# A change to a kernel

A Trainium2 kernel in Tile. Each change is traced through the code before it is run; then its result is given, and at the end why.

## The inputs

From the reference program:

~~~python
D_MODEL = 1024
BATCH = 1
SEQ = 1024
DEPTH = 2
N_META = 16
D_MIX = 1024
FOURIER_HEADS = 4
FOURIER_HEAD_DIM = 64
D_FOURIER = FOURIER_HEADS * FOURIER_HEAD_DIM
POOL_WINDOWS = (2, 4, 8, 16)
N_POOL_GROUPS = 4
POOL_GROUP_DIM = 64
D_POOL = N_POOL_GROUPS * POOL_GROUP_DIM
MLA_HEADS = 4
QK_NOPE_DIM = 128
QK_ROPE_DIM = 64
V_HEAD_DIM = 128
D_ATTN = MLA_HEADS * V_HEAD_DIM
Q_LORA_RANK = 384
KV_LORA_RANK = 256
ROPE_THETA = 10000.0
QUERY_BLOCK = 128
NORM_EPS = 1e-6
IN_SIZES = (D_FOURIER, D_FOURIER, D_POOL, D_POOL, Q_LORA_RANK, KV_LORA_RANK, QK_ROPE_DIM, D_ATTN)
D_IN = 2 * D_FOURIER + 2 * D_POOL + Q_LORA_RANK + KV_LORA_RANK + QK_ROPE_DIM + D_ATTN
kernel_name = "hymba_fnet_pool_mla_encoder"
_drawn_inputs = setup_inputs
def setup_inputs(seed: int = 0) -> dict:
    key = jax.random.key(seed)
    ks = jax.random.split(key, 13)
    f32 = jnp.float32
    nrm = lambda k, shape, fan: jax.random.normal(k, shape, f32) * (fan ** -0.5)
    return {
        "x": jax.random.normal(ks[0], (BATCH, SEQ, D_MODEL), f32),
        "meta_tokens": jax.random.normal(ks[1], (N_META, D_MODEL), f32),
        "norm_w": 1.0 + 0.02 * jax.random.normal(ks[2], (DEPTH, D_MODEL), f32),
        "w_in": nrm(ks[3], (DEPTH, D_MODEL, D_IN), D_MODEL),
        "fourier_w": nrm(ks[4], (DEPTH, FOURIER_HEADS, FOURIER_HEAD_DIM, FOURIER_HEAD_DIM), FOURIER_HEAD_DIM),
        "pool_w": nrm(ks[5], (DEPTH, N_POOL_GROUPS, POOL_GROUP_DIM, POOL_GROUP_DIM), POOL_GROUP_DIM),
        "pool_scale": 1.0 + 0.02 * jax.random.normal(ks[6], (DEPTH, D_POOL), f32),
        "q_norm_w": 1.0 + 0.02 * jax.random.normal(ks[7], (DEPTH, Q_LORA_RANK), f32),
        "w_uq": nrm(ks[8], (DEPTH, Q_LORA_RANK, MLA_HEADS * (QK_NOPE_DIM + QK_ROPE_DIM)), Q_LORA_RANK),
        "kv_norm_w": 1.0 + 0.02 * jax.random.normal(ks[9], (DEPTH, KV_LORA_RANK), f32),
        "w_ukv": nrm(ks[10], (DEPTH, KV_LORA_RANK, MLA_HEADS * (QK_NOPE_DIM + V_HEAD_DIM)), KV_LORA_RANK),
        "w_out": nrm(ks[11], (DEPTH, D_MIX, D_MODEL), D_MIX),
        "final_norm_w": 1.0 + 0.02 * jax.random.normal(ks[12], (D_MODEL,), f32),
    }
def setup_inputs(seed=0):
    import zlib
    import numpy as np
    out = dict(_drawn_inputs(seed))
    spreads = {}
    factors = {'norm_w': 4.224,
     'pool_scale': 7.785,
     'q_norm_w': 8.0,
     'kv_norm_w': 8.0,
     'final_norm_w': 2.888}
    for name, (base, spread) in spreads.items():
        noise = np.random.default_rng([zlib.crc32(name.encode()), seed]).standard_normal(out[name].shape)
        drawn = base * np.exp(spread * noise) if base else spread * noise
        out[name] = __import__('jax').numpy.asarray(drawn.astype(out[name].dtype))
    for name, factor in factors.items():
        out[name] = (out[name] * factor).astype(out[name].dtype)
    return out
~~~

## The kernel

This version passes the check below. Parts that the changes do not touch are left out, as marked.

~~~python
import math
from contextlib import ExitStack
import concourse.bass as bass
import concourse.tile as tile
from concourse import mybir
from concourse.masks import make_identity
from concourse._compat import with_exitstack
F32 = mybir.dt.float32
F32R = mybir.dt.float32r
AF = mybir.ActivationFunctionType
ALU = mybir.AluOpType
AX = mybir.AxisListType
P = 128
L = 1040
META = 16
DEPTH = 2
D = 1024
KC = D // P
HEADS = 4
EPS = 1e-6
SCALE = 192.0 ** -0.5
NF = 262
COL = dict(f=0, fg=256, p=512, pg=768, cq=1024, ckv=1408, kr=1664, ag=1728)
FULL = [(0, 348), (348, 348), (696, 344)]
REAL = [(0, 512), (512, 512)]
V_NORM, V_PS, V_Q, V_KV, V_FIN = 0, 16, 20, 26, 30
NVEC = 38
def fp(ap):
    return ap.bitcast(F32)
@with_exitstack
def hymba_encoder(ctx: ExitStack, tc: tile.TileContext, ht, win, wkr, vecs, fw, pw, wuq, wuk, wuv,
                  wout, cos_t, sin_t, dft_t, feat_t, fix_t, out):
    nc = tc.nc
    ctr = [0]
    def nm(s):
        ctr[0] += 1
        return f"{s}_{ctr[0]}"
    const = ctx.enter_context(tc.tile_pool(name="const", bufs=1))
    sl_pool = ctx.enter_context(tc.tile_pool(name="slabs", bufs=NSLAB))
    w_pool = ctx.enter_context(tc.tile_pool(name="weights", bufs=7))
    k2_pool = ctx.enter_context(tc.tile_pool(name="mid", bufs=NMID))
    sm_pool = ctx.enter_context(tc.tile_pool(name="small", bufs=4))
    psum = ctx.enter_context(tc.tile_pool(name="psum", bufs=6, space=bass.MemoryType.PSUM))
    dram = ctx.enter_context(tc.tile_pool(name="scratch", bufs=1, space=bass.MemoryType.DRAM))
    def slab(name, dt=F32, shape=(P, 1056)):
        return sl_pool.tile(list(shape), dt, tag="slab", name=nm(name))
    def mid(name, shape, dt=F32R):
        return k2_pool.tile(list(shape), dt, tag="mid", name=nm(name))
    def small(name, shape, bufs=4):
        return sm_pool.tile(list(shape), F32, tag=name, name=nm(name), bufs=bufs)
    def bank(tag="mm"):
        return psum.tile([P, 512], F32, tag=tag, name=nm(tag), bufs=NMM if tag == "mm" else 8 - NMM)
    def mm(o, a, b, first, last):
        nc.tensor.matmul(o, a, b, start=first, stop=last)
    def mm3(o, wh, wl, xh, xl, first, last):
        mm(o, wh, xh, first, False)
        mm(o, wh, xl, False, False)
        mm(o, wl, xh, False, last)
    def hilo(hi, lo, src):
        nc.scalar.copy(hi, src)
        nc.vector.tensor_tensor(lo, src, fp(hi), ALU.subtract)
    wide = const.tile([P, 512], F32R, name="ones")
    nc.vector.memset(fp(wide), 1.0)
    ones = wide[:, 0:P]
    warm = bank("t")
    for _ in range(NWARM):
        mm(warm, ones, wide, True, True)
    del warm
    ident = const.tile([P, P], F32, name="ident")
    make_identity(nc, ident)
    vec = const.tile([P, NVEC], F32, name="vec")
    fix = const.tile([P, 2, 16], F32, name="fix")
    turn = const.tile([P, 2], F32, name="turn")
    iv = ident[:, 0:96].rearrange("p (a t c) -> p t a c", a=3, t=2)
    def col(base, i):
        return vec[:, base + i:base + i + 1]
    jobs = []
    for l in range(DEPTH):
        for name in ("ckv", "kr", "p", "pg", "f", "fg", "ag", "cq"):
            if name == "kr":
                for hf in range(2):
                    jobs.append(("kr", wkr[l, :, 4 * hf:4 * hf + 4, :], 4, 64))
                continue
            halves = [(t, hf) for t in range({"ag": 4, "cq": 3}.get(name, 2)) for hf in range(2)]
            if l == 0 and name == "ckv":
                halves = [(0, 0), (1, 0), (0, 1), (1, 1)]
            for t, hf in halves:
# ... lines 88 to 100 left out
    raw, split = {}, {}
    pos = [0, 0, 0]
    def w_load(upto):
        while pos[0] < min(upto, len(jobs)):
            kind, src, k, m = jobs[pos[0]]
            t = w_pool.tile([P, k, m], F32, tag="raw", name=nm("wraw"), bufs=3)
            nc.sync.dma_start(t, src)
            raw[pos[0]] = t
            pos[0] += 1
    def w_split(upto):
        while pos[1] < min(upto, len(jobs)):
            i = pos[1]
            kind, src, k, m = jobs[i]
            r = raw.pop(i)
            if kind == "kr":
                t = w_pool.tile([P, k, 2 * m], F32R, tag="whl", name=nm("whl"))
                hilo(t[:, :, 0:m], t[:, :, m:2 * m], r)
                split[i] = (t, None)
            elif kind == "pair":
                t = slab("wp", F32R, (P, 2, k, m))
                hilo(t[:, 0], t[:, 1], r)
                split[i] = (t[:, 0], t[:, 1])
            else:
                hi = w_pool.tile([P, k, m], F32R, tag="whl", name=nm("whi"))
                lo = w_pool.tile([P, k, m], F32R, tag="whl", name=nm("wlo"))
                hilo(hi, lo, r)
                split[i] = (hi, lo)
            pos[1] += 1
    def w_get():
        i = pos[2]
        ahead = i + 1
        while ahead < min(i + 3, len(jobs)) and jobs[ahead][0] != "pair":
            ahead += 1
        w_load(ahead)
        w_split(ahead)
        w_load(ahead + 2)
        pos[2] += 1
        return split.pop(i)
    def inv_rms(ssq, n, count, eps_row=None, alloc=None, mul=1.0, more=()):
        alloc = alloc or slab
        v, y, t = alloc("v"), alloc("y"), alloc("nt")
        if n > 512:
            sh, sl = alloc("sh", F32R), alloc("sl", F32R)
            hilo(sh[:, :n], sl[:, :n], ssq[:, :n])
        for c0, m in (FULL if n == L else REAL if n == L - META else [(0, n)]):
            b = bank("t")
            if n > 512:
                mm(b[:, :m], ones, sh[:, c0:c0 + m], True, False)
                mm(b[:, :m], ones, sl[:, c0:c0 + m], False, True)
            else:
                parts = [ssq] + list(more)
                for i, q in enumerate(parts):
                    mm(b[:, :m], fp(ones), q[:, c0:c0 + m], i == 0, i == len(parts) - 1)
            if eps_row is None:
                nc.vector.tensor_scalar(v[:, c0:c0 + m], b[:, :m], 1.0 / count, EPS, ALU.mult, ALU.add)
            else:
                nc.vector.scalar_tensor_tensor(v[:, c0:c0 + m], b[:, :m], 1.0 / count, eps_row[:, c0:c0 + m],
                                               ALU.mult, ALU.add)
        nc.scalar.activation(y[:, :n], v[:, :n], AF.Abs_reciprocal_sqrt)
        nc.scalar.activation(t[:, :n], y[:, :n], AF.Square)
        nc.vector.scalar_tensor_tensor(t[:, :n], t[:, :n], -0.5 * mul, v[:, :n], ALU.mult, ALU.mult)
        nc.vector.scalar_tensor_tensor(y[:, :n], t[:, :n], 1.5 * mul, y[:, :n], ALU.add, ALU.mult)
        return v, y
    def add_square(acc, x, n):
        q = slab("sq")
        nc.scalar.activation(q[:, :n], x[:, :n], AF.Square)
        if acc is None:
            return q
        nc.vector.tensor_tensor(acc[:, :n], acc[:, :n], q[:, :n], ALU.add)
        return acc
    def norm_in(l, k, hh, hl, h):
        w = col(V_NORM, 8 * l + k)
        nc.scalar.activation(hh, h, AF.Copy, scale=w)
        nc.vector.scalar_tensor_tensor(hl, h, w, fp(hh), ALU.mult, ALU.subtract)
    h1_d = dram.tile([KC, P, L], F32, name="h1_d")
    part_d = [dram.tile([KC, P, L], F32, name=f"part_d{l}") for l in range(DEPTH)]
    gate_d = [dram.tile([HEADS, P, L], F32, name=f"gate_d{l}") for l in range(DEPTH)]
# ... lines 178 to 180 left out
    for i in range(2):
        kind, src, k, m = jobs[i]
        first.append((src, w_pool.tile([P, k, m], F32, tag="raw", name=nm("wraw"), bufs=3),
                      w_pool.tile([P, k, m], F32R, tag="whl", name=nm("whi")),
                      w_pool.tile([P, k, m], F32R, tag="whl", name=nm("wlo"))))
    def first_load(i, ks):
        src, r, hi, lo = first[i]
        nc.sync.dma_start(r[:, ks], src[:, ks])
    def first_split(i, ks):
        src, r, hi, lo = first[i]
        hilo(hi[:, ks], lo[:, ks], r[:, ks])
    for k in range(KC):
        h = slab("h")
        if k == 0:
            first_load(0, slice(0, 1))
        for c0, n in (FULL if k == 0 else [(0, L)]):
            nc.sync.dma_start(h[:, c0:c0 + n], ht[k, :, c0:c0 + n])
            if k == 0 and c0 == 0:
                first_load(1, slice(0, 1))
        if k == 1:
            first_load(0, slice(1, 4))
            first_load(1, slice(1, 4))
            pos[0] = 2
        hs.append(h)
        if k == 3:
            w_load(3)
    for k in range(KC):
        hh, hl = slab("hh", F32R), slab("hl", F32R)
        if k == 0:
            first_split(0, slice(0, 1))
        for c0, n in (FULL if k == 0 else [(0, L)]):
            norm_in(0, k, hh[:, c0:c0 + n], hl[:, c0:c0 + n], hs[k][:, c0:c0 + n])
            if k == 0 and c0 == 0:
                first_split(1, slice(0, 1))
        HH.append((hh, hl))
        if k == 0:
            for src, r, hi, lo in first:
                nc.gpsimd.tensor_copy(hi[:, 1, 0:1], fp(hh[:, 1000:1001]))
            first_split(0, slice(1, 4))
            first_split(1, slice(1, 4))
            for i in range(2):
                split[i] = first[i][2:]
            pos[1] = 2
            del first
    for h in hs:
        ssq = add_square(ssq, h, L)
    hs = []
    nc.sync.dma_start(fix, fix_t)
    for l in range(DEPTH):
        off = 0 if l == 0 else META
        NQ = L - off
        CQ = FULL if l == 0 else REAL
        h_src = ht if l == 0 else h1_d
        def in_tile(chunks, o0, evac):
            bs = [bank() for _ in chunks]
            for hf in range(2):
                hi, lo = w_get()
                for (c0, n), b in zip(chunks, bs):
                    for kk in range(4):
# ... lines 240 to 245 left out
            for (c0, n), b in zip(chunks, bs):
                evac(b[:, :n], c0, n)
        def run(gen):
            for _ in gen:
                pass
        def raw_tile(chunks, o0):
            z = slab("z")
            return z, in_tile(chunks, o0, lambda b, c0, n: nc.scalar.copy(z[:, c0:c0 + n], b))
        def scaled_tile(chunks, o0, shift=0, fn=None):
            z = slab("u")
            def evac(b, c0, n):
                o = z[:, shift + c0:shift + c0 + n]
                nc.vector.tensor_tensor(o, b, R[:, o0 + c0:o0 + c0 + n], ALU.mult)
                if fn is not None:
                    nc.scalar.activation(o, o, fn)
            return z, in_tile(chunks, o0, evac)
        def tile_now(pair):
            run(pair[1])
            return pair[0]
        zk = []
        if l == 0:
            zk = [slab("z"), slab("z")]
            bs = [[bank() for _ in FULL] for _ in range(2)]
            for hf in range(2):
                ws = [w_get(), w_get()]
# ... lines 271 to 276 left out
            for z, bt in zip(zk, bs):
                for (c0, n), b in zip(FULL, bt):
                    nc.scalar.copy(z[:, c0:c0 + n], b[:, :n])
            del ws, bs
            vh, R = inv_rms(ssq, L, D)
        else:
            zk.append(tile_now(raw_tile(FULL, 0)))
            vh, R = inv_rms(ssq, L, D)
            zk.append(tile_now(raw_tile(FULL, 0)))
        er = slab("er")
        nc.vector.tensor_scalar(er[:, :L], vh[:, :L], EPS, None, ALU.mult)
        s = add_square(add_square(None, zk[0], L), zk[1], L)
        del vh, ssq
        kz = slab("kz")
        ktmp = slab("ktmp")
        bs = [bank() for _ in FULL]
        for hf in range(2):
            t, _ = w_get()
            for ci, (c0, n) in enumerate(FULL):
                for kk in range(4):
                    k = 4 * hf + kk
                    b = bs[ci]
                    if k == 0:
                        mm(b[:, :n], t[:, kk, :], HH[k][0][:, c0:c0 + n], True, False)
                    mm(b[0:64, :n], t[:, kk, 0:64], HH[k][1][:, c0:c0 + n], False, False)
                    if k > 0:
                        mm(b[:, :n], t[:, kk, :], HH[k][0][:, c0:c0 + n], False, k == KC - 1)
        for (c0, n), b in zip(FULL, bs):
# ... lines 305 to 315 left out
        def normed(z, s, n, count, wbase, er_ap, mul=1.0):
            _, rr = inv_rms(s, n, count, er_ap, mul=mul)
            for i, zz in enumerate(z):
                nc.vector.scalar_tensor_tensor(zz[:, :n], zz[:, :n], col(wbase, i), rr[:, :n], ALU.mult, ALU.mult)
        def parts_of(z, n):
            res = []
            for zz in z:
                hi, lo = slab("ch", F32R), slab("cl", F32R)
                hilo(hi[:, :n], lo[:, :n], zz[:, :n])
                res.append((hi, lo))
            return res
# ... lines 327 to 372 left out
        MIX = [None] * 4
        def split_mix(i, m):
            hi, lo = slab("mh", F32R), slab("ml", F32R)
            hilo(hi[:, :NQ], lo[:, :NQ], m[:, :NQ])
            MIX[i] = (hi, lo)
        def pool_mix(j):
            m = slab("pm")
            hi, lo = yp[j]
            for c0, n in CQ:
                b = bank()
                mm3(b[:, :n], pwh[:, j, :], pwl[:, j, :], hi[:, off + c0:off + c0 + n], lo[:, off + c0:off + c0 + n],
                    True, True)
                nc.vector.scalar_tensor_tensor(m[:, c0:c0 + n], b[:, :n], col(V_PS, 2 * l + j), PG[j][:, c0:c0 + n],
                                               ALU.mult, ALU.mult)
            split_mix(2 + j, m)
            yp[j] = PG[j] = None
        FH = []
# ... lines 390 to 403 left out
        PG.append(tile_now(scaled_tile(CQ, off, fn=AF.Silu)))
        yp.append(windows(0))
        PG.append(tile_now(scaled_tile(CQ, off, fn=AF.Silu)))
# ... lines 407 to 411 left out
        FG = [tile_now(scaled_tile(CQ, off, fn=AF.Silu))]
# ... lines 413 to 423 left out
        for part in range(2):
# ... lines 425 to 429 left out
        FG.append(tile_now(scaled_tile(CQ, off, fn=AF.Silu)))
        Y = [slab("y0"), slab("y1")]
# ... lines 432 to 524 left out
        for t in range(3):
# ... lines 526 to 528 left out
            if t == 0:
                CK = parts_of(zk, L)
                del zk
            if t == 1:
                KRH, KRL = slab("krh", F32R), slab("krl", F32R)
                hilo(KRH[:, :L], KRL[:, :L], ka[:, :L])
                del ka
        del HH, z
        def nope(src, kc, chunks, name):
            hi, lo = slab(name + "h", F32R), slab(name + "l", F32R)
            wh, wl = w_get()
            for c0, n in chunks:
                b = bank()
                for k in range(kc):
                    mm3(b[:, :n], wh[:, k, :], wl[:, k, :], src[k][0][:, c0:c0 + n], src[k][1][:, c0:c0 + n],
                        k == 0, k == kc - 1)
                hilo(hi[:, c0:c0 + n], lo[:, c0:c0 + n], b[:, :n])
            return hi, lo
        KN = [nope(CK, 2, FULL, "kn") for _ in range(HEADS)]
        for o in range(KC):
# ... lines 549 to 559 left out
            if o == 0:
                normed(zq, s, NQ, 384, V_Q + 3 * l, er[:, off:off + NQ], SCALE)
                del s, er
            if o == 3:
                CQN = parts_of(zq, NQ)
                del zq
        del MIX
        cs, sn = slab("cos"), slab("sin")
        nc.sync.dma_start(cs[:, :NQ], cos_t[:, off:off + NQ])
# ... lines 569 to 571 left out
        w1, w2 = w_get(), w_get()
        for c0, n in CQ:
            r = slice(c0, c0 + n)
            b1, b2 = bank(), bank()
            for b, (wh, wl) in ((b1, w1), (b2, w2)):
                for k in range(3):
                    mm3(b[:, :n], wh[:, k, :], wl[:, k, :], CQN[k][0][:, r], CQN[k][1][:, r], k == 0, k == 2)
            nc.vector.tensor_tensor(q1[:, r], b1[:, :n], cs[:, r], ALU.mult)
            nc.vector.tensor_tensor(tb[:, r], b1[:, :n], sn[:, r], ALU.mult)
            nc.vector.tensor_tensor(ta[:, r], b2[:, :n], sn[:, r], ALU.mult)
            nc.vector.tensor_tensor(q2[:, r], b2[:, :n], cs[:, r], ALU.mult)
        nc.vector.tensor_tensor(q1[:, :NQ], q1[:, :NQ], ta[:, :NQ], ALU.subtract)
        nc.vector.tensor_tensor(q2[:, :NQ], q2[:, :NQ], tb[:, :NQ], ALU.add)
        del ta, tb, cs, sn
        parts = []
        for q in (q1, q2):
            hi, lo = slab("qrh", F32R), slab("qrl", F32R)
            hilo(hi[:, :NQ], lo[:, :NQ], q[:, :NQ])
            parts += [hi, lo]
        del q1, q2, q, hi, lo
        QR = []
        for h in range(HEADS):
            t = slab("qr", F32R)
            for i, src in enumerate(parts):
                nc.sync.dma_start(fp(t[32 * i:32 * i + 32, :NQ]), fp(src[32 * h:32 * h + 32, :NQ]))
            QR.append(t)
        del parts, src, t
        crh = const.tile([P, 2, 96], F32R, name=nm("crh"), tag="crh")
        crl = const.tile([P, 2, 96], F32R, name=nm("crl"), tag="crl")
        for i, t in enumerate((crh, crl)):
            for k in range(2):
                for r in range(0, 96, 16):
                    nc.vector.tensor_copy(t[:, k, r:r + 16], fp(CK[k][i][:, 1024:1040]))
        wv = [w_get() for _ in range(2)]
        VV = []
        vr = [const.tile([96, 512], F32R, name=nm("vr"), tag=f"vr{t}") for t in range(2)]
# ... lines 608 to 610 left out
        for c in range(9):
            b = bank()
            m = 96 if c == 8 else P
            for k in range(2):
# ... lines 615 to 619 left out
            if c == 8:
                for t in range(2):
                    nc.scalar.activation(vr[t], b[0:96, :], AF.Copy, scale=turn[0:96, t:t + 1])
                    nc.vector.scalar_tensor_tensor(vr[t][64:96, :], b[64:96, :], turn[64:96, t:t + 1],
                                                   fp(vr[t][64:96, :]), ALU.mult, ALU.subtract)
            else:
                v = slab("v", F32R, (P, 2, 512))
                hilo(v[:, 0, :], v[:, 1, :], b)
                VV.append(v)
        del CK, wv
        QN = [nope(CQN, 3, CQ, "qn") for _ in range(2)]
        groups = [(h, g, [256 * g, 256 * g + P]) for h in range(HEADS) for g in range(4)]
        def scores(h, c):
            qs = slice(c, c + P)
            (qh, ql), (kh, kl) = QN[h], KN[h]
            mx = small("mx", [P, 4])
            bs = []
            for i, (c0, n) in enumerate(FULL):
                ks = slice(c0, c0 + n)
                o = bank()[:, :n]
                mm(o, qh[:, qs], kh[:, ks], True, False)
                mm(o, qh[:, qs], kl[:, ks], False, False)
                mm(o, ql[:, qs], kh[:, ks], False, False)
                mm(o, QR[h][:, qs], KRH[:, ks], False, False)
                mm(o, QR[h][:, qs], KRL[:, ks], False, True)
                nc.vector.tensor_reduce(mx[:, i:i + 1], o, AX.X, ALU.max)
                bs.append(o)
            nc.vector.tensor_reduce(mx[:, 3:4], mx[:, 0:3], AX.X, ALU.max, negate=True)
            return P, mx, bs
        def rest_parts():
            q3, qr3 = mid("q3", [P, 4, P]), mid("qr3", [P, 64])
            nc.gpsimd.memset(fp(q3), 0.0)
            for h in range(HEADS):
                r = slice(16 * h, 16 * h + 16)
                nc.gpsimd.tensor_copy(q3[:, h, 16 * h:16 * h + 16], fp(QN[h][0][:, 1024:1040]))
                nc.gpsimd.tensor_copy(q3[:, h, 64 + 16 * h:80 + 16 * h], fp(QN[h][1][:, 1024:1040]))
                nc.gpsimd.tensor_copy(qr3[:, r], fp(QR[h][:, 1024:1040]))
            return q3, qr3
        def scores_rest(parts):
            q3, qr3 = parts
            mx = small("mx", [P, 4])
            s3, bs = slab("s3"), []
            for i, (c0, n) in enumerate(FULL):
                ks = slice(c0, c0 + n)
                b = bank()
                o, s = b[0:64, :n], s3[0:64, ks]
                for h in range(HEADS):
                    if h == 0:
                        mm(b[:, :n], q3[:, h, :], KN[h][0][:, ks], True, False)
                    mm(o, q3[:, h, 0:64], KN[h][1][:, ks], False, False)
                mm(o, qr3, KRH[:, ks], False, False)
                mm(o, qr3, KRL[:, ks], False, False)
                for h in range(1, HEADS):
                    mm(b[:, :n], q3[:, h, :], KN[h][0][:, ks], False, h == HEADS - 1)
                nc.scalar.copy(s, b[64:128, :n])
                nc.vector.tensor_tensor(s, o, s, ALU.add)
                nc.vector.tensor_reduce(mx[0:64, i:i + 1], s, AX.X, ALU.max)
                bs.append(s)
            nc.vector.tensor_reduce(mx[0:64, 3:4], mx[0:64, 0:3], AX.X, ALU.max, negate=True)
            return 64, mx, bs, s3
        def transposes_rest(p):
            t3 = sm_pool.tile([P, 2, 8, 64], F32R, tag="t3", name=nm("t3"), bufs=1)
            r3 = sm_pool.tile([16, 2, 64], F32R, tag="r3", name=nm("r3"), bufs=1)
            b = bank("t")
            bv = b.rearrange("p (a c) -> p a c", a=8)
            for kc in range(8):
                nc.tensor.transpose(bv[:, kc, :], p[0:64, kc * P:(kc + 1) * P], ident[0:64, 0:64])
            hilo(t3[:, 0], t3[:, 1], bv)
            b = bank("t")
            nc.tensor.transpose(b[0:16, 0:64], p[0:64, 1024:1040], ident[0:64, 0:64])
            hilo(r3[:, 0, :], r3[:, 1, :], b[0:16, 0:64])
            return t3, r3
        def soft(sc, rem=None):
            m, mx, bs, *own = sc
            p = own[0] if own else slab("p")
            sums = small("sums", [P, 4])
            for i, (c0, n) in enumerate(FULL):
                nc.scalar.activation(p[0:m, c0:c0 + n], bs[i], AF.Exp, bias=mx[0:m, 3:4],
                                     accum_out=sums[0:m, i:i + 1])
            nc.vector.tensor_reduce(sums[0:m, 3:4], sums[0:m, 0:3], AX.X, ALU.add)
            nc.vector.reciprocal(sums[0:m, 3:4], sums[0:m, 3:4])
            if rem is None:
                nc.vector.tensor_scalar(p[0:m, :L], p[0:m, :L], sums[0:m, 3:4], None, ALU.mult)
            else:
                nc.scalar.activation(rem, p[:, 1024:1040], AF.Copy, scale=sums[:, 3:4])
                nc.vector.tensor_scalar(p[:, :1024], p[:, :1024], sums[:, 3:4], None, ALU.mult)
            return p
        def transposes(grp, which):
            h, g, rem, ps, pt = grp
            extra = l == 0 and g == 3
            hr = slice(16 * h, 16 * h + 16)
            for kp in which:
                b = bank("t")
                if kp == 4:
                    nc.tensor.transpose(b[0:32, 0:P], rem, ident)
                    pr = sm_pool.tile([96, P], F32R, tag="pr", name=nm("pr"), bufs=2)
                    nc.scalar.copy(pr[0:32, :], b[0:32, 0:P])
                    nc.scalar.copy(pr[64:96, :], fp(pr[0:32, :]))
                    nc.vector.tensor_tensor(pr[32:64, :], b[0:32, 0:P], fp(pr[0:32, :]), ALU.subtract)
                    pt[4] = [pr]
                    if extra:
                        pe_ = sm_pool.tile([96, 16], F32R, tag="pe", name=nm("pe"), bufs=1)
                        nc.gpsimd.memset(fp(pe_), 0.0)
                        for r, i in ((0, 0), (32, 1), (64, 0)):
                            nc.gpsimd.tensor_copy(pe_[r:r + 16, :], fp(rest[1][:, i, hr]))
                        pt[4].append(pe_)
                    continue
                hi, lo = mid("pth", [P, 2, 272]), mid("ptl", [P, 2, 272])
                bv = b.rearrange("p (a c) -> p a c", a=2)
                for a in range(2):
                    kc = 2 * kp + a
                    for t in range(2):
                        nc.tensor.transpose(bv[:, a, t * P:(t + 1) * P], ps[t][:, kc * P:(kc + 1) * P], ident)
                hilo(hi[:, :, 0:256], lo[:, :, 0:256], bv)
                if extra:
                    for i, t in enumerate((hi, lo)):
                        nc.gpsimd.tensor_copy(t[:, :, 256:272], fp(rest[0][:, i, 2 * kp:2 * kp + 2, hr]))
                pt[kp] = (hi, lo)
        gate, mixa, WP = {}, {}, []
        def values(grp):
            h, g, _, _, pt = grp
            c = 256 * g
            n = min(256 if l or g < 3 else 272, NQ - c)
            if h not in mixa:
                mixa[h] = (slab("mah", F32R), slab("mal", F32R))
            b = bank()
            vs = slice(h * P, h * P + P)
            for kc in range(8):
                ph, pl = pt[kc // 2][0][:, kc % 2, 0:n], pt[kc // 2][1][:, kc % 2, 0:n]
                mm(b[:, :n], VV[kc][:, 0, vs], ph, kc == 0, False)
                mm(b[:, :n], VV[kc][:, 0, vs], pl, False, False)
                mm(b[:, :n], VV[kc][:, 1, vs], ph, False, False)
            mm(b[:, 0:P], vr[0][:, vs], pt[4][0], False, False)
            if n > 256:
                mm(b[:, 256:n], vr[0][:, vs], pt[4][1], False, False)
            mm(b[:, P:256], vr[1][:, vs], pt[4][0], False, True)
            m = small("om", [P, 272], 2)
            nc.vector.tensor_tensor(m[:, :n], b[:, :n], gate[h][:, c:c + n], ALU.mult)
            hi, lo = mixa[h]
            hilo(hi[:, c:c + n], lo[:, c:c + n], m[:, :n])
        CO = [(0, 256), (256, 256), (512, 264), (776, 264)] if l == 0 else [(256 * i, 256) for i in range(4)]
        last = l + 1 == DEPTH
        HN, ssn, sq_end = [], None, []
        def out_mm(ci, o):
            c0, n = CO[ci]
            b = bank()
            for k in range(4):
                mm3(b[:, :n], WP[o][0][:, k, :], WP[o][1][:, k, :], mixa[k][0][:, c0:c0 + n],
                    mixa[k][1][:, c0:c0 + n], k == 0, k == 3)
            return b
        def out_load(ci, q):
            c0, n = CO[ci]
            t = slab("hq", shape=(P, 4, 264))
            nc.sync.dma_start(t[:, :, :n], part_d[l][4 * q:4 * q + 4, :, c0:c0 + n].rearrange("o p n -> p o n"))
            return t
        def out_evac(ci, o, b, t):
            c0, n = CO[ci]
            cs_ = slice(c0, c0 + n)
            h = t[:, o % 4, :n]
            nc.vector.tensor_tensor(h, h, b[:, :n], ALU.add)
            if not last:
                norm_in(l + 1, o, HN[o][0][:, cs_], HN[o][1][:, cs_], h)
            if o == 0:
                nc.scalar.activation(ssn[:, cs_], h, AF.Square)
            else:
                q = mid("sq", [P, 272], F32)
                nc.scalar.activation(q[:, :n], h, AF.Square)
                if last and ci == 3 and o >= 6:
                    sq_end.append(q)
                    return
                eng = nc.vector if last and ci == 3 else nc.gpsimd
                eng.tensor_tensor(ssn[:, cs_], ssn[:, cs_], q[:, :n], ALU.add)
            if last and ci < 3:
                nc.scalar.activation(h, h, AF.Copy, scale=col(V_FIN, o))
            if not last and o % 4 == 3:
                nc.sync.dma_start(h1_d[o - 3:o + 1, :, cs_].rearrange("o p n -> p o n"), t[:, :, :n])
        def final_rms(ci):
            c0, n = CO[ci]
            return inv_rms(ssn[:, c0:c0 + n], n, D, more=sq_end, alloc=lambda s_, dt=F32: mid(s_, [P, 272], dt))[1]
        def final_out(ci, ts, r):
            c0, n = CO[ci]
            for o in range(KC):
                h = ts[o // 4][:, o % 4, :n]
                eng = nc.gpsimd if ci == 2 or o in (1, 3, 5) else nc.vector
                eng.tensor_tensor(h, h, r[:, :n], ALU.mult)
                if o % 2 == 1:
                    nc.sync.dma_start(out[o - 1:o + 1, :, c0:c0 + n].rearrange("o p n -> p o n"),
                                      ts[o // 4][:, o % 4 - 1:o % 4 + 1, :n])
        prev, pend, rest = None, None, None
        for gi, (h, g, tiles) in enumerate(groups):
            if g == 0:
                gate[h] = slab("gate")
                nc.sync.dma_start(gate[h][:, :NQ], gate_d[l][h, :, :NQ])
            cur = (h, g, small("rm", [P, 32], 3), [], [None] * 5)
            sc = scores(h, tiles[0])
            if gi == 0:
                cur[3].append(soft(sc, cur[2][:, 0:16]))
                QN.append(nope(CQN, 3, CQ, "qn"))
            if pend is not None:
                values(pend)
                if pend[1] == 3:
                    gate.pop(pend[0])
            if gi > 0:
                cur[3].append(soft(sc, cur[2][:, 0:16]))
            if prev is not None:
                transposes(prev, (0, 1))
            sc = scores(h, tiles[1])
            if gi == 0:
                QN.append(nope(CQN, 3, CQ, "qn"))
                del CQN
                if l == 0:
                    rest = rest_parts()
            if prev is not None:
                transposes(prev, (2, 3, 4))
                prev[3].clear()
            cur[3].append(soft(sc, cur[2][:, 16:32]))
            if l == 0 and gi == 2:
                rest = soft(scores_rest(rest))
            if l == 0 and gi == 3:
                rest = transposes_rest(rest)
            if g == 3:
                QN[h] = KN[h] = QR[h] = None
            if gi >= 12:
                WP += [w_get(), w_get()]
            pend, prev = prev, cur
        del QN, KN, QR, KRH, KRL
        values(pend)
        tq = out_load(0, 0)
        early = [out_mm(0, o) for o in range(3)]
        transposes(prev, (0, 1, 2, 3, 4))
        prev[3].clear()
        early.append(out_mm(0, 3))
        values(prev)
        del VV, prev, cur, pend, rest
        gate.clear()
        if not last:
            HN += [(slab("hh", F32R), slab("hl", F32R)) for _ in range(KC)]
        ssn = slab("ssq")
        fin, r = None, None
        for ci in range(4):
            ts = []
            for o in range(KC):
                if o % 4 == 0:
                    t = tq if tq is not None else out_load(ci, o // 4)
                    tq = None
                    ts.append(t)
                b = early.pop(0) if early else out_mm(ci, o)
                out_evac(ci, o, b, t)
                if o == 1 and fin is not None:
                    r = final_rms(ci - 1)
            if last:
                if fin is not None:
                    final_out(ci - 1, fin, r)
                fin = ts
            del t, ts
        if last:
            for o in range(KC):
                h = fin[o // 4][:, o % 4, :CO[3][1]]
                nc.scalar.activation(h, h, AF.Copy, scale=col(V_FIN, o))
            final_out(3, fin, final_rms(3))
        else:
            HH, ssq = HN, ssn
        del mixa, WP, HN, ssn, fin, r
NSLAB = 36
NMID = 10
NMM = 6
NWARM = 9
TILE_OF = dict(f=0, fg=2, p=4, pg=6, cq=8, ckv=11, ag=13)
def _tables():
    import numpy as np
    def parts(x):
        hi = x.astype(np.float32)
        def r12(v):
            m, e = np.frexp(v)
            return np.ldexp(np.rint(m * 4096.0) / 4096.0, e)
        hi = r12(x)
        lo = r12(x - hi)
        return hi.astype(np.float32), lo.astype(np.float32)
    inv = np.float32(1.0) / (10000.0 ** (np.arange(0, 64, 2) / 64)).astype(np.float32)
    ang = (np.arange(L, dtype=np.float32)[:, None] * inv[None, :]).astype(np.float64)
    cos_t = np.tile(np.cos(ang).astype(np.float32).T, (4, 1))
    sin_t = np.tile(np.sin(ang).astype(np.float32).T, (4, 1))
    n = np.arange(261)
    dft = np.zeros((4, 261, 2, NF), np.float32)
    half = np.where((n == 0) | (n == 260), 0.5, 1.0)[:, None]
    for ty in range(4):
        odd = ty % 2
        k = 2 * np.arange(260 if odd else 261) + odd
        th = 2.0 * np.pi * ((n[:, None] * k[None, :]) % L) / L
        t = (np.cos(th) if ty < 2 else np.sin(th)) * half
        t[np.abs(t) < 1e-12] = 0.0
        dft[ty, :, 0, :len(k)], dft[ty, :, 1, :len(k)] = parts(t)
    main = np.zeros((4, 3, P, 2, NF), np.float32)
    main[:, 0:2] = dft[:, 0:256].reshape(4, 2, P, 2, NF)
    for ty in range(4):
        e = 5 * (ty % 2)
        for r, i in ((0, 0), (32, 0), (64, 1)):
            main[ty, 2, r + e:r + e + 5, 0] = dft[ty, 256:261, i]
    dft = main
    c = np.arange(64)
    th = 2.0 * np.pi * ((c[:, None] * c[None, :]) % 64) / 64
    feat = np.zeros((P, 2, P), np.float32)
    nrm = 1.0 / math.sqrt(L * 64)
    for b in range(2):
        feat[64 * b:64 * b + 64, 0, 64 * b:64 * b + 64] = np.cos(th) * nrm
        feat[64 * b:64 * b + 64, 1, 64 * b:64 * b + 64] = np.sin(th) * nrm
    fix = np.ones((P, 2, 16), np.float32)
    for g, w in enumerate((2, 4, 8, 16)):
        r = slice(64 * (g % 2), 64 * (g % 2) + 64)
        for s in range(16):
            i = s if s < 8 else L - 16 + s
            cnt = min(i + w // 2, L) - max(i - w // 2, 0)
            fix[r, g // 2, s] = w / cnt
    return dict(cos_t=cos_t, sin_t=sin_t, dft_t=dft, feat_t=feat, fix_t=fix)
def layout(x, meta_tokens, norm_w, w_in, fourier_w, pool_w, pool_scale, q_norm_w, w_uq, kv_norm_w, w_ukv,
# ... lines 935 to 941 left out
    for name, c0 in starts.items():
        for t in range(cnt.get(name, 2)):
            win[:, TILE_OF[name] + t] = w4[..., c0 + P * t:c0 + P * t + P].transpose(0, 2, 1, 3)
    wkr = w4[..., 1664:1728].transpose(0, 2, 1, 3)
    def cols(v):
        return v.reshape(-1, P).T
    vecs = np.concatenate([cols(norm_w), cols(pool_scale), cols(q_norm_w), cols(kv_norm_w), cols(final_norm_w)], 1)
    fw = np.zeros((DEPTH, 2, P, P), np.float32)
    pw = np.zeros((DEPTH, 2, P, P), np.float32)
    for j in range(2):
        for b in range(2):
            s = slice(64 * b, 64 * b + 64)
            fw[:, j, s, s] = fourier_w[:, 2 * j + b]
            pw[:, j, s, s] = pool_w[:, 2 * j + b]
# ... lines 956 to 966 left out
_INS = ["ht", "win", "wkr", "vecs", "fw", "pw", "wuq", "wuk", "wuv", "wout", "cos_t", "sin_t", "dft_t", "feat_t",
        "fix_t"]
def kernel(**inputs):
# ... lines 970 to 975 left out
    for name in _INS:
        a = np.ascontiguousarray(lay[name])
        arrays[f"in_{name}"] = a
        args.append(nc.dram_tensor(f"in_{name}", a.shape, mybir.dt.from_np(a.dtype), kind="ExternalInput").ap())
    args.append(nc.dram_tensor("out_0", (KC, P, L - META), F32, kind="ExternalOutput").ap())
# ... lines 981 to 986 left out
~~~

## The check

Each version is built for the chip and then run in the instruction-level simulator with its race detector on. The run must end, and the outputs must be finite and agree with the reference within bounds. A version can fail by a data race, a semaphore race, a deadlock, NaN or inf, wrong values, a read of memory that it has not written, or a refusal by the build. The simulator fills memory that was never written with NaN and refuses most reads of bytes that still belong to an earlier tile. Tile gives a tile its slot at its first write; tiles of one tag take their slots in the order in which the code first writes them, while other ready work may be reordered; a deadlock over slots is found when the kernel is built.

## Change 1, to the kernel above

~~~diff
--- before.py
+++ after.py
@@ -38,18 +38,28 @@
     const = ctx.enter_context(tc.tile_pool(name="const", bufs=1))
     sl_pool = ctx.enter_context(tc.tile_pool(name="slabs", bufs=NSLAB))
     w_pool = ctx.enter_context(tc.tile_pool(name="weights", bufs=7))
-    k2_pool = ctx.enter_context(tc.tile_pool(name="mid", bufs=NMID))
     sm_pool = ctx.enter_context(tc.tile_pool(name="small", bufs=4))
-    psum = ctx.enter_context(tc.tile_pool(name="psum", bufs=6, space=bass.MemoryType.PSUM))
     dram = ctx.enter_context(tc.tile_pool(name="scratch", bufs=1, space=bass.MemoryType.DRAM))
     def slab(name, dt=F32, shape=(P, 1056)):
         return sl_pool.tile(list(shape), dt, tag="slab", name=nm(name))
+    phase = []
+    def open_phase(name, bufs):
+        cms = [tc.tile_pool(name=nm(name), bufs=bufs, reuse_waits="tile"),
+               tc.tile_pool(name=nm(name + "_psum"), bufs=2, space=bass.MemoryType.PSUM, reuse_waits="tile")]
+        phase[:] = [name, cms] + [c.__enter__() for c in cms]
+    def close_phase():
+        for c in reversed(phase[1]):
+            c.__exit__(None, None, None)
     def mid(name, shape, dt=F32R):
-        return k2_pool.tile(list(shape), dt, tag="mid", name=nm(name))
+        return phase[2].tile(list(shape), dt, tag="mid", name=nm(name))
+    def pbuf(name, shape, dt=F32R):
+        return phase[2].tile(list(shape), dt, tag="part", name=nm(name), bufs=NPART)
     def small(name, shape, bufs=4):
         return sm_pool.tile(list(shape), F32, tag=name, name=nm(name), bufs=bufs)
     def bank(tag="mm"):
-        return psum.tile([P, 512], F32, tag=tag, name=nm(tag), bufs=NMM if tag == "mm" else 8 - NMM)
+        front = phase[0] == "front"
+        tag = tag if front else "mm"
+        return phase[3].tile([P, 512], F32, tag=tag, name=nm(tag), bufs=(6 if front else 4) if tag == "mm" else 2)
     def mm(o, a, b, first, last):
         nc.tensor.matmul(o, a, b, start=first, stop=last)
     def mm3(o, wh, wl, xh, xl, first, last):
@@ -59,6 +69,7 @@
     def hilo(hi, lo, src):
         nc.scalar.copy(hi, src)
         nc.vector.tensor_tensor(lo, src, fp(hi), ALU.subtract)
+    open_phase("front", NMID)
     wide = const.tile([P, 512], F32R, name="ones")
     nc.vector.memset(fp(wide), 1.0)
     ones = wide[:, 0:P]
@@ -227,6 +238,8 @@
     hs = []
     nc.sync.dma_start(fix, fix_t)
     for l in range(DEPTH):
+        if l > 0:
+            open_phase("front", NMID)
         off = 0 if l == 0 else META
         NQ = L - off
         CQ = FULL if l == 0 else REAL
@@ -628,6 +641,9 @@
                 VV.append(v)
         del CK, wv
         QN = [nope(CQN, 3, CQ, "qn") for _ in range(2)]
+        b = b1 = b2 = o = None
+        close_phase()
+        open_phase("back", NSQ)
         groups = [(h, g, [256 * g, 256 * g + P]) for h in range(HEADS) for g in range(4)]
         def scores(h, c):
             qs = slice(c, c + P)
@@ -647,7 +663,8 @@
             nc.vector.tensor_reduce(mx[:, 3:4], mx[:, 0:3], AX.X, ALU.max, negate=True)
             return P, mx, bs
         def rest_parts():
-            q3, qr3 = mid("q3", [P, 4, P]), mid("qr3", [P, 64])
+            q3 = phase[2].tile([P, 5, P], F32R, tag="q3", name=nm("q3"), bufs=1)
+            qr3, q3 = q3[:, 4, 0:64], q3[:, 0:4, :]
             nc.gpsimd.memset(fp(q3), 0.0)
             for h in range(HEADS):
                 r = slice(16 * h, 16 * h + 16)
@@ -704,37 +721,47 @@
                 nc.scalar.activation(rem, p[:, 1024:1040], AF.Copy, scale=sums[:, 3:4])
                 nc.vector.tensor_scalar(p[:, :1024], p[:, :1024], sums[:, 3:4], None, ALU.mult)
             return p
-        def transposes(grp, which):
+        def transposes(grp):
             h, g, rem, ps, pt = grp
-            extra = l == 0 and g == 3
-            hr = slice(16 * h, 16 * h + 16)
-            for kp in which:
-                b = bank("t")
-                if kp == 4:
-                    nc.tensor.transpose(b[0:32, 0:P], rem, ident)
-                    pr = sm_pool.tile([96, P], F32R, tag="pr", name=nm("pr"), bufs=2)
-                    nc.scalar.copy(pr[0:32, :], b[0:32, 0:P])
-                    nc.scalar.copy(pr[64:96, :], fp(pr[0:32, :]))
-                    nc.vector.tensor_tensor(pr[32:64, :], b[0:32, 0:P], fp(pr[0:32, :]), ALU.subtract)
-                    pt[4] = [pr]
-                    if extra:
-                        pe_ = sm_pool.tile([96, 16], F32R, tag="pe", name=nm("pe"), bufs=1)
-                        nc.gpsimd.memset(fp(pe_), 0.0)
-                        for r, i in ((0, 0), (32, 1), (64, 0)):
-                            nc.gpsimd.tensor_copy(pe_[r:r + 16, :], fp(rest[1][:, i, hr]))
-                        pt[4].append(pe_)
-                    continue
-                hi, lo = mid("pth", [P, 2, 272]), mid("ptl", [P, 2, 272])
-                bv = b.rearrange("p (a c) -> p a c", a=2)
-                for a in range(2):
-                    kc = 2 * kp + a
+            for kq in range(2):
+                b = phase[3].tile([P, 2, 512], F32, tag="tt", name=nm("tt"), bufs=2)
+                for a in range(4):
+                    ks = slice((4 * kq + a) * P, (4 * kq + a + 1) * P)
                     for t in range(2):
-                        nc.tensor.transpose(bv[:, a, t * P:(t + 1) * P], ps[t][:, kc * P:(kc + 1) * P], ident)
-                hilo(hi[:, :, 0:256], lo[:, :, 0:256], bv)
-                if extra:
-                    for i, t in enumerate((hi, lo)):
-                        nc.gpsimd.tensor_copy(t[:, :, 256:272], fp(rest[0][:, i, 2 * kp:2 * kp + 2, hr]))
-                pt[kp] = (hi, lo)
+                        for r in range(2):
+                            rows = slice(64 * r, 64 * r + 64)
+                            o = b[:, r, 64 * (2 * a + t):64 * (2 * a + t) + 64]
+                            nc.tensor.transpose(o, ps[t][rows, ks], ident[rows, rows])
+                pt[kq] = b
+        def evict(grp, kq):
+            h, g, rem, ps, pt = grp
+            b = pt[kq]
+            hi, lo = pbuf("pth", [P, 4, 272]), pbuf("ptl", [P, 4, 272])
+            hv = hi[:, :, 0:256].rearrange("p a (t c) -> p a t c", t=2)
+            lv = lo[:, :, 0:256].rearrange("p a (t c) -> p a t c", t=2)
+            for r in range(2):
+                cols = slice(64 * r, 64 * r + 64)
+                hilo(hv[:, :, :, cols], lv[:, :, :, cols], b[:, r, :].rearrange("p (a t c) -> p a t c", a=4, t=2))
+            if l == 0 and g == 3:
+                for i, t in enumerate((hi, lo)):
+                    nc.gpsimd.tensor_copy(t[:, :, 256:272], fp(rest[0][:, i, 4 * kq:4 * kq + 4, 16 * h:16 * h + 16]))
+            pt[kq] = (hi, lo)
+        def last_keys(grp, b=None):
+            h, g, rem, ps, pt = grp
+            b = bank() if b is None else b
+            nc.tensor.transpose(b[0:32, 0:P], rem, ident)
+            pr = sm_pool.tile([96, P], F32R, tag="pr", name=nm("pr"), bufs=2)
+            nc.scalar.copy(pr[0:32, :], b[0:32, 0:P])
+            nc.scalar.copy(pr[64:96, :], fp(pr[0:32, :]))
+            nc.vector.tensor_tensor(pr[32:64, :], b[0:32, 0:P], fp(pr[0:32, :]), ALU.subtract)
+            pt[2] = [pr]
+            if l == 0 and g == 3:
+                pe_ = sm_pool.tile([96, 16], F32R, tag="pe", name=nm("pe"), bufs=1)
+                nc.gpsimd.memset(fp(pe_), 0.0)
+                for r, i in ((0, 0), (32, 1), (64, 0)):
+                    nc.gpsimd.tensor_copy(pe_[r:r + 16, :], fp(rest[1][:, i, 16 * h:16 * h + 16]))
+                pt[2].append(pe_)
+            ps.clear()
         gate, mixa, WP = {}, {}, []
         def values(grp):
             h, g, _, _, pt = grp
@@ -745,14 +772,18 @@
             b = bank()
             vs = slice(h * P, h * P + P)
             for kc in range(8):
-                ph, pl = pt[kc // 2][0][:, kc % 2, 0:n], pt[kc // 2][1][:, kc % 2, 0:n]
+                if kc == 4:
+                    yield
+                ph, pl = (q[:, kc % 4, 0:n] for q in pt[kc // 4])
                 mm(b[:, :n], VV[kc][:, 0, vs], ph, kc == 0, False)
                 mm(b[:, :n], VV[kc][:, 0, vs], pl, False, False)
                 mm(b[:, :n], VV[kc][:, 1, vs], ph, False, False)
-            mm(b[:, 0:P], vr[0][:, vs], pt[4][0], False, False)
+                if kc % 4 == 3:
+                    ph = pl = pt[kc // 4] = None
+            mm(b[:, 0:P], vr[0][:, vs], pt[2][0], False, False)
             if n > 256:
-                mm(b[:, 256:n], vr[0][:, vs], pt[4][1], False, False)
-            mm(b[:, P:256], vr[1][:, vs], pt[4][0], False, True)
+                mm(b[:, 256:n], vr[0][:, vs], pt[2][1], False, False)
+            mm(b[:, P:256], vr[1][:, vs], pt[2][0], False, True)
             m = small("om", [P, 272], 2)
             nc.vector.tensor_tensor(m[:, :n], b[:, :n], gate[h][:, c:c + n], ALU.mult)
             hi, lo = mixa[h]
@@ -795,7 +826,7 @@
                 nc.sync.dma_start(h1_d[o - 3:o + 1, :, cs_].rearrange("o p n -> p o n"), t[:, :, :n])
         def final_rms(ci):
             c0, n = CO[ci]
-            return inv_rms(ssn[:, c0:c0 + n], n, D, more=sq_end, alloc=lambda s_, dt=F32: mid(s_, [P, 272], dt))[1]
+            return inv_rms(ssn[:, c0:c0 + n], n, D, more=sq_end, alloc=lambda s_, dt=F32: pbuf(s_, [P, 272], dt))[1]
         def final_out(ci, ts, r):
             c0, n = CO[ci]
             for o in range(KC):
@@ -805,34 +836,38 @@
                 if o % 2 == 1:
                     nc.sync.dma_start(out[o - 1:o + 1, :, c0:c0 + n].rearrange("o p n -> p o n"),
                                       ts[o // 4][:, o % 4 - 1:o % 4 + 1, :n])
-        prev, pend, rest = None, None, None
+        def turn_over(grp):
+            transposes(grp)
+            evict(grp, 0)
+            last_keys(grp)
+        prev, pend, rest, gen = None, None, None, iter(())
         for gi, (h, g, tiles) in enumerate(groups):
             if g == 0:
                 gate[h] = slab("gate")
                 nc.sync.dma_start(gate[h][:, :NQ], gate_d[l][h, :, :NQ])
-            cur = (h, g, small("rm", [P, 32], 3), [], [None] * 5)
+            cur = (h, g, small("rm", [P, 32], 3), [], [None] * 3)
             sc = scores(h, tiles[0])
+            if pend is not None:
+                evict(pend, 1)
+                gen = values(pend)
+                next(gen)
+            cur[3].append(soft(sc, cur[2][:, 0:16]))
             if gi == 0:
-                cur[3].append(soft(sc, cur[2][:, 0:16]))
                 QN.append(nope(CQN, 3, CQ, "qn"))
-            if pend is not None:
-                values(pend)
-                if pend[1] == 3:
-                    gate.pop(pend[0])
-            if gi > 0:
-                cur[3].append(soft(sc, cur[2][:, 0:16]))
-            if prev is not None:
-                transposes(prev, (0, 1))
+            if gi == 1:
+                turn_over(prev)
             sc = scores(h, tiles[1])
             if gi == 0:
                 QN.append(nope(CQN, 3, CQ, "qn"))
                 del CQN
                 if l == 0:
                     rest = rest_parts()
-            if prev is not None:
-                transposes(prev, (2, 3, 4))
-                prev[3].clear()
+            run(gen)
+            if pend is not None and pend[1] == 3:
+                gate.pop(pend[0])
             cur[3].append(soft(sc, cur[2][:, 16:32]))
+            if gi > 1:
+                turn_over(prev)
             if l == 0 and gi == 2:
                 rest = soft(scores_rest(rest))
             if l == 0 and gi == 3:
@@ -843,13 +878,17 @@
                 WP += [w_get(), w_get()]
             pend, prev = prev, cur
         del QN, KN, QR, KRH, KRL
-        values(pend)
         tq = out_load(0, 0)
-        early = [out_mm(0, o) for o in range(3)]
-        transposes(prev, (0, 1, 2, 3, 4))
-        prev[3].clear()
-        early.append(out_mm(0, 3))
-        values(prev)
+        early = [out_mm(0, 0)]
+        evict(pend, 1)
+        run(values(pend))
+        transposes(prev)
+        evict(prev, 0)
+        early.append(out_mm(0, 1))
+        last_keys(prev, phase[3].tile([P, 2, 512], F32, tag="tt", name=nm("tt"), bufs=2)[:, 0, :])
+        evict(prev, 1)
+        run(values(prev))
+        del gen
         del VV, prev, cur, pend, rest
         gate.clear()
         if not last:
@@ -880,9 +919,13 @@
         else:
             HH, ssq = HN, ssn
         del mixa, WP, HN, ssn, fin, r
+        b = h = None
+        sq_end.clear()
+        close_phase()
 NSLAB = 36
 NMID = 10
-NMM = 6
+NSQ = 3
+NPART = 4
 NWARM = 9
 TILE_OF = dict(f=0, fg=2, p=4, pg=6, cq=8, ckv=11, ag=13)
 def _tables():
~~~

### Trace

1. Hunks in order.
- Pools: the `mid` and `psum` pools become phase pools. "front" has `mid` bufs 10, `mm` 6 banks and `t` 2. "back" has `mid` 3, `part` 4, `mm` 4 (every `bank("t")` becomes `mm`), plus `tt` of 2 tiles of two banks.
- The phase opens before the constants, again for l > 0, and swaps after the first two `nope(CQN…)` calls.
- `q3`/`qr3` become one tile, tag `q3`.
- `transposes` works on 64-row halves into a two-bank `tt` tile. `evict` and `last_keys` are split from it.
- `values` becomes a generator that yields at kc 4. `pt` has 3 entries.
- `final_rms` allocates from `part`.
- The group loop and the tail are reordered, and `NSLAB` stays 36.

2. PSUM size. Front: 6 + 2 = 8 banks. Back: 4 + 2·2 = 8 banks. A `tt` tile `[P, 2, 512]` F32 is 4 KiB per partition, exactly two banks. Both totals fit.

3. Do two row tiles write one bank? `ps[t][rows, ks]` with r = 0 uses rows 0–63 and writes `b[:, 0, …]`; r = 1 uses rows 64–127 and writes `b[:, 1, …]`. The Trainium skill's PSUM page forbids different row tiles in one bank at the same time; here r selects the bank. Columns for a = 3, t = 1 end at 64·7 + 64 = 512. `o = b[:, r, 64 * (2 * a + t):64 * (2 * a + t) + 64]` closes this.

4. Does `evict` restore the layout? In bank r, block 2a + t holds the 64 queries of half r. `hv[:, :, :, cols]` places them at t·128 + 64r, so query order is kept. `pt[kc // 4]` with `kc % 4` finds key chunk 4·kq + a. The 272-column tail comes from `rest[0][:, i, 4*kq:4*kq+4, …]`, shape [P, 4, 16], matching.

5. Is every `pt` entry written before `values` reads it? At gi = 1, `turn_over(group 0)` fills `pt[0]` and `pt[2]`, leaving a PSUM tile in `pt[1]`. At gi = 2 `evict(pend, 1)` replaces it before `values(pend)`. At the tail, group 14 gets `evict(pend, 1)`, and group 15 gets both evictions and `last_keys`. No read comes before its writer.

6. `tt` and `part` slots. Each group takes two `tt` tiles, both evicted before the next group's transposes. The tail's third tile takes the slot freed by `evict(prev, 0)`. `part` holds 2 + 2 tiles per group, and the first two are dropped after kc = 3. `final_rms` takes three of four. No cycle lies inside these tags.

7. `mm` slots in a middle trip, gi = 5. `scores` on tile 0 takes 3 and `values` takes the fourth across its yield. `scores` on tile 1 takes the three freed by `soft`. `last_keys` takes the bank freed by `m`. Four are enough if each `soft` can run.

8. Can each `soft` run? It writes a slab `p`, so slabs are counted at gi = 0, l = 0. Before the loop: VV 8 (the c = 8 chunk goes to `vr`), KN 8, QN 4 (two heads), QR 4, KRH/KRL 2, CQN 6 (three hi/lo pairs). That is 32. `gate[0]` makes 33.

9. First trip continued. `soft(sc, cur[2][:, 0:16])` writes `p`: 34. `QN.append(nope(CQN, 3, CQ, "qn"))` writes hi and lo: 36, the whole of `NSLAB = 36`. Then `scores(h, tiles[1])`, then a second `nope`, whose hi and lo are tiles 37 and 38. Who frees a slab before them? KN, QR, KR, the earlier QN, VV, `gate` and `p` all have later readers, so only the six CQN tiles can be freed.

10. That is a demand of 38 against 36, yet the starting code passes with the same order here, so the difference must be resolved. `nope` first puts matmuls into a bank, and only `hilo(hi[:, c0:c0 + n], lo[:, c0:c0 + n], b[:, :n])` writes the slab. At l = 0, `CQ = FULL` has three chunks. If all three chunks' matmuls finish into three banks, CQN has no reader left (this is its last `nope`), six slabs come free, and `hilo` may then take tiles 37 and 38. In the starting code `scores` on tile 1 holds three of the six `mm` banks and `nope` has the other three. It just fits.

11. The same moment after the change, with `bufs=(6 if front else 4)`. `close_phase()` and `open_phase("back", NSQ)` come before the loop, so `mm` has 4 banks. `scores(h, tiles[1])` comes first in tag order and takes three. The second `nope` gets one bank, for chunk (0, 348). Its `hilo` needs slab 37, and all 36 are held. Chunk (348, 348) needs another bank.

12. Can a `scores` bank come free? Each is read by `tensor_reduce` and then by the `Exp` of `soft(sc, cur[2][:, 16:32])`. That `Exp` first-writes a new `p` slab, which follows the `nope` slabs in code order and so is tile 39 of the tag. It cannot get its slot ahead of 37 and 38.

13. Can CQN come free otherwise? Every chunk runs `mm3` over `src[k][0]` and `src[k][1]` for k = 0…2, so all six tiles are read by chunks 1 and 2, which have no bank. Can `p` of tile 0 come free? `transposes` of group 0 handles both `ps[0]` and `ps[1]`, is called at gi = 1, and its `tt` tiles hold columns of both; `last_keys` does not read `p`. So `p` is held until the group's second `p` exists.

14. Could reordering avoid it by running the second `nope` before `scores` on tile 1? Banks of tag `mm` are first written in code order, so the three score banks come first. `rest_parts` reads QN[3] and frees nothing. The cycle is closed: `hilo` waits for a slab, the slab for CQN's last matmuls, those for a bank, the bank for `soft`, and `soft` for a slab behind `hilo`'s.

15. Remaining places, briefly. At gi = 3 the slab demand reaches 37 (33 with `mixa`, `s3`, two of prev, one of cur). There `transposes(prev)` needs only `tt`, so it may run early and release two. At l = 1, `REAL` has two chunks, still more than the one bank left.

16. Phase close: `sc` and perhaps `bs` keep Python names to old banks when a pool closes. The printed lines do not show that this matters, and nothing rests on it.

17. Weighing. The layouts, the row-tile banks and the group hand-over close. The slab-and-bank cycle in the first group of layer 0 depends only on counts and tag order, so it holds on every schedule. The forecast is a deadlock over slots, found when the kernel is built.

Verdict before the run: it deadlocks (chance of passing: 6 in 100).

### Result

The version deadlocked.

~~~text
DeadlockException: Deadlock detected!
Tile pe_753_4644 (needed by I-4645, InstMemset from kernel.py::760) is waiting for a slot of tag 'pe' of pool 'small' (bufs=1); all of that tag's slots are held by pe_657_4038.
Tile wraw_853_5263 (needed by I-5264, InstDMACopy from kernel.py::118) is waiting for a slot of tag 'raw' of pool 'weights' (bufs=3); all of that tag's slots are held by wraw_517_3161, wraw_525_3205, wraw_851_5258.
Tile mm_551_3361 (needed by I-3362, InstMatmult from kernel.py::64) is waiting for a slot of tag 'mm' of pool 'back_psum_530' (bufs=4); all of that tag's slots are held by mm_545_3325, mm_546_3332, mm_547_3339, mm_550_3349.
Tile qnh_548_3347 (needed by I-3359, InstTensorCopy from kernel.py::70) is waiting for a slot of tag 'slab' of pool 'slabs' (bufs=36); all of that tag's slots are held by ch_426_2684, ch_428_2688, ch_430_2692, cl_427_2685, cl_429_2689, cl_431_2693, gate_531_3251, knh_358_2314, knh_366_2349, knh_374_2384, knh_382_2419, knl_359_2315, knl_367_2350, knl_375_2385, knl_383_2420, krh_345_2216, krl_346_2217, p_537_3277, qnh_513_3155, qnh_521_3199, qnh_539_3286, qnl_514_3156, qnl_522_3200, qnl_540_3287, qr_482_3002, qr_483_3007, qr_484_3012, qr_485_3017, v_497_3071, v_499_3081, v_501_3091, v_503_3101,  [cut]
If the tiles on a line above must be live at the same time, raise bufs= for their tag or give some of them another tag.
  line 1024, in kernel: with tile.TileContext(nc, schedule_with_timeline_sim=True) as tc:
~~~

## Trying a fix

Steps 11 to 14 found this fault: `qnh_548` is the slab of the second `nope`, `ch_*`/`cl_*` are the CQN tiles behind it, `mm_545` to `mm_547` are the scores and `mm_550` is its first chunk; `mm_551` finds no bank among `bufs=4`. The slab list is cut. Issuing that `nope` before the scores on tile 1 supplies its banks.

~~~diff
--- before.py
+++ after.py
@@ -855,10 +855,10 @@
             if gi == 0:
                 QN.append(nope(CQN, 3, CQ, "qn"))
+                QN.append(nope(CQN, 3, CQ, "qn"))
+                del CQN
             if gi == 1:
                 turn_over(prev)
             sc = scores(h, tiles[1])
             if gi == 0:
-                QN.append(nope(CQN, 3, CQ, "qn"))
-                del CQN
                 if l == 0:
                     rest = rest_parts()
~~~

Before the second `nope`, the first soft frees the tile 0 score banks and the first `nope` can evict into slabs 35 and 36. Three of four banks then hold all chunks, CQN's last matmuls run, and six slabs come free; 38 less 6 leaves 32. Later trips reach 37 only where the previous group's transposes can release two first. The remaining risk is a hidden fault at the phase swaps, where `sc` still names old banks. Chance of passing: 80 in 100.

The patched version passed the check.

The pass confirms that issuing the last `nope` before the tile 1 scores cures the fault; the patched version was not run on a chip. Given up is only that trip's order, in which the scores came first; the phases and four banks stay. The forecast's "Later trips reach 37" falls short: at gi = 3 of layer 0 code order asks for 33 + `s3` + two of prev + two of cur = 38, which the early release of two brings to 36.

## Why change 1 failed

The deciding rule is one that the check states: tiles of one tag are first written in code order, so no reordering can put a later bank or slab ahead. Before the change, `NMM = 6` protected these lines: three banks for the scores and three for the last `nope` let CQN's readers finish before `hilo` needed a slab.

On a chip. The build stops while the instructions are being ordered, so no program exists and nothing reaches a chip.

The trace in hindsight. The forecast was right; steps 8 to 14 decided it and hold.

Step 15 stops short where "the slab demand reaches 37" with one of cur. For `gi > 1`, `turn_over(prev)` stands after the second `soft`, so code order goes on to 38. Its release still holds: `transposes(prev)` may run early and give back two, and the patched version keeps that order and passed.

Step 16's doubt about names kept at `close_phase()` was not settled by the failing version, whose schedule stopped inside the first "back" phase. The patched version closes its phases in the same way, with `sc` uncleared, and passed. Step 15's remark on layer 1, "still more than the one bank left", was not tested alone. Step 8 takes slabs such as those of `FG` and `Y`, whose last uses are likely in left-out lines, as free by then; the full tag in the message fits that.

To carry over. When a change cuts the slots of one tag, recount every place where a tile of a second, full tag is freed only after work that needs the first tag, taking first writes in code order.
